# A change to a kernel

A Trainium2 kernel in raw Bass. Each change is traced through the code before it is run; then its result is given, and at the end why.

## The inputs

From the reference program:

~~~python
D_MODEL = 2048
BATCH = 1
SEQ = 256
DEPTH = 1
HEAD_DIM = 128
DIL_GROUPS = ((128, 1), (512, 4), (2048, 16))
HEADS_PER_DIL_GROUP = 4
N_HEADS_A = HEADS_PER_DIL_GROUP * len(DIL_GROUPS)
N_HEADS_B = 4
WIDTH_A = N_HEADS_A * HEAD_DIM
WIDTH_B = N_HEADS_B * HEAD_DIM
A_OUT = HEADS_PER_DIL_GROUP * HEAD_DIM
D_IN = 3 * WIDTH_A + 3 * WIDTH_B + 2 * D_MODEL
D_FF = 5632
CONV_WIDTH = 3
PLE_DIM = 256
BLOCK = 128
RMS_EPS = 1e-6
ALIBI_MAX = 8.0
N_Q_HEADS = 16
N_KV_HEADS = 2
HEAD_DIM_2 = 64
Q_PER_KV = N_Q_HEADS // N_KV_HEADS
WINDOW = 128
ATTN_WIDTH = N_Q_HEADS * HEAD_DIM_2
KV_WIDTH = N_KV_HEADS * HEAD_DIM_2
SSM_GROUP = 16
SSM_GROUPS = 32
SSM_WIDTH = SSM_GROUP * SSM_GROUPS
SSM_STATE = 64
DT_MIN = 0.001
DT_MAX = 0.1
IN_COLS = ATTN_WIDTH + 2 * KV_WIDTH + SSM_WIDTH + 2 * D_MODEL
NEG_BIG = -1e30
_drawn_inputs = setup_inputs
def setup_inputs(seed=0):
    out = dict(first_inputs(seed))
    for name, value in second_inputs(seed + 1).items():
        if name != "x":
            out[name + "_2"] = value
    return out
def setup_inputs(seed=0):
    import zlib
    import numpy as np
    out = dict(_drawn_inputs(seed))
    spreads = {}
    factors = {'conv_b': 6.741,
     'attn_norm_g_2': 8.0,
     'b_in_2': 8.0,
     'attn_sinks_2': 8.0,
     'ssm_a_re_2': 64.0,
     'ssm_a_im_2': 64.0,
     'ssm_log_dt_2': 64.0,
     'ssm_b_re_2': 64.0,
     'ssm_b_im_2': 64.0,
     'ssm_c_re_2': 64.0,
     'ssm_c_im_2': 64.0,
     'b_glu_2': 8.0,
     'ffn_norm_g_2': 5.733,
     'conv_b_2': 8.0,
     'final_norm_g_2': 7.775}
    for name, (base, spread) in spreads.items():
        noise = np.random.default_rng([zlib.crc32(name.encode()), seed]).standard_normal(out[name].shape)
        drawn = base * np.exp(spread * noise) if base else spread * noise
        out[name] = __import__('jax').numpy.asarray(drawn.astype(out[name].dtype))
    for name, factor in factors.items():
        out[name] = (out[name] * factor).astype(out[name].dtype)
    return out
~~~

## The kernel

This version passes the check below. Parts that the changes do not touch are left out, as marked.

~~~python
import math
from contextlib import ExitStack
import numpy as np
import concourse.bass as bass
from concourse import mybir
F32 = mybir.dt.float32
F32R = mybir.dt.float32r
I32 = mybir.dt.int32
ALU = mybir.AluOpType
ACT = mybir.ActivationFunctionType
AX = mybir.AxisListType
P = 128
TOK = 256
D = 2048
DT = D // P
FF = 5632
FT = FF // P
EPS = 1e-6
NEG = -1e30
PIECE_KT = 4
GROUP = 256
RING = 4
CROSSED = ((0, 0), (1, 0), (0, 1), (1, 1), (0, 2), (0, 3), (1, 2), (1, 3))
ACROSS = tuple((s, j) for j in range(4) for s in range(2))
DILATIONS = (1, 4, 16)
QA, KA, VA, QB, KB, VB, GATE_A, GATE_B = 0, 12, 24, 36, 40, 44, 48, 64
HEADS_A, HEADS_B = 12, 4
HEADS_2, KV_2, HD_2 = 16, 2, 64
Q2, K2, V2, U2, GATE_AT, GATE_SSM, PROJ2 = 0, 8, 9, 10, 14, 30, 46
STATE_TILES, STATE_BLOCK, STATE_RING, ROT_RING = 16, 4, 4, 3
ORDER_2 = [U2, U2 + 2, K2] + list(range(Q2, K2, 2)) + list(range(GATE_AT, PROJ2, 2))
LEAD = 4
# ... lines 33 to 42 left out
def which(place, count, n):
    return [u for u in range(count) if place(u) == n]
BLK = 384
TAB = {"dist0": (0, BLK), "dist1": (BLK, BLK), "dist2": (2 * BLK, BLK), "penb": (3 * BLK, BLK),
       "distw": (4 * BLK, BLK),
       "tri": (5 * BLK, P), "ident": (5 * BLK + P, P), "ones": (5 * BLK + 2 * P, P)}
TAB_COLS = 5 * BLK + 3 * P
SIN, COS, NEG_SIN = 0, 1, 2
STATE_IM, STATE_RE = 0, 1
# ... lines 52 to 59 left out
PAR_COLS = _at
class Stage:
    def __init__(self, name, slots, bodies, x, x_ready, evac):
        self.name, self.slots, self.bodies = name, slots, bodies
        self.x, self.x_ready, self.evac = x, x_ready, evac
        self.crossed, self.spare, self.late, self.hi_first = (), None, {}, None
        self.written_out = 1
        self.pieces = [-(-kt // PIECE_KT) for _, _, kt, _ in slots]
        self.ppb = sum(self.pieces)
        assert self.ppb % RING == 0
    def walk(self, first):
        crossed = self.crossed if first else ()
        return list(crossed) + [(s, j) for s, n in enumerate(self.pieces) for j in range(n) if (s, j) not in crossed]
    def through(self, i, s):
        if isinstance(i, int) and i == 0:
            return max(n for n, (at, _) in enumerate(self.walk(True)) if at == s) + 1
        return i * self.ppb + sum(self.pieces[:s + 1])
def place(stages):
    piece = group = 0
    done = {"act": 0, "dve": 0}
    owner, before, last = [], [], {}
    for st in stages:
        st.piece0, st.group0, st.evac0 = piece, group, done[st.evac]
        n = st.bodies * len(st.slots)
        for g in range(n):
# ... lines 85 to 88 left out
            last[at] = group + g
        piece += st.bodies * st.ppb
        group += n
    for st in stages:
        st.owner, st.before = owner, before
    return piece, group
def build(nc, a, out):
    with ExitStack() as ctx:
        def sb(name, shape, dt=F32, scope=ctx):
            return scope.enter_context(nc.sbuf_tensor(name, shape, dt))
        def sem(name):
            return ctx.enter_context(nc.semaphore(name))
# ... lines 101 to 127 left out
        def table(name):
            at, n = TAB[name]
            return tab[:, at:at + n]
        def param(name, j):
            return par[:, PAR[name][0] + j:PAR[name][0] + j + 1]
        def param_at(name, j):
            return par[:, bass.ds(PAR[name][0] + j, 1)]
        ident, ones, tri = table("ident"), table("ones"), table("tri")
        def over(kept, *buffers):
            with ExitStack() as scope:
                if kept:
                    sb(f"skip{len(names)}", [P, kept], scope=scope)
                names.append(kept)
                return [sb(*b, scope=scope) for b in buffers]
        names = []
        T = TOK
# ... lines 144 to 170 left out
        rot_dram = nc.dram_tensor("rot_kept", (STATE_TILES, P, 3 * TOK), F32, kind="Internal").ap()
        b_dram = nc.dram_tensor("b_kept", (STATE_TILES, 96, TOK), F32, kind="Internal").ap()
        c_dram = nc.dram_tensor("c_kept", (P, STATE_TILES * 64), F32, kind="Internal").ap()
        bank = [ctx.enter_context(nc.psum_tensor(f"bank{i}", [P, 512], F32)) for i in range(2)]
        ps_a = [ctx.enter_context(nc.psum_tensor(f"ps_a{i}", [P, 512], F32)) for i in range(2)]
        ps_t = [ctx.enter_context(nc.psum_tensor(f"ps_t{i}", [P, 512], F32)) for i in range(2)]
        ps_o = ctx.enter_context(nc.psum_tensor("ps_o", [P, 512], F32))
        ps_n = ctx.enter_context(nc.psum_tensor("ps_n", [P, 512], F32))
# ... lines 179 to 220 left out
        def cols(w, kt, x0, step, at=0):
            return (a[w], lambda i: i * (step // G * P) + at // G * P, kt, x0)
        def main_x(first):
            return lambda j: (split_ready, first + j + 1)
        act_x, f_x, p_x = (act_hi, act_lo), (f_hi, f_lo), (p_hi, p_lo)
        G = GROUP
        SPLIT = {}
        at = 0
# ... lines 229 to 239 left out
        st_in = Stage("in", pair("w_in"), QB // 4, act_x, main_x(SPLIT["mix"]), "dve")
        st_mix = Stage("mix", tiles("w_in", range(QB, QB + 36, 2)), 1, act_x, None, "dve")
        st_rest = Stage("rest", [cols("w_in", 16, 0, 2 * G, (QB + 36) * P), cols("w_in", 16, 0, 2 * G, (QB + 38) * P)],
                        2, act_x, None, "dve")
# ... lines 244 to 249 left out
        st_gate = Stage("ple_gate", pair("w_ple_gate"), 4, act_x, main_x(SPLIT["ple_gate"]), "act")
        st_in2 = Stage("in2", tiles("w_in_2", ORDER_2[:20]), 1, act_x, main_x(SPLIT["mix2"]), "dve")
        st_in2b = Stage("in2b", tiles("w_in_2", ORDER_2[20:21]), 1, act_x, None, "dve")
        st_glu = Stage("glu", [cols("w_glu_2", 4, 8, 0, k * G) for k in range(4)], 1, (x2_hi, x2_lo),
# ... lines 254 to 259 left out
        st_down2 = Stage("down2", quad("w_down_2", FT), 2, f_x, lambda j: (f_ready, 22 + 2 * j + 2), "dve")
        stages = [st_in, st_mix, st_rest, st_branch, st_out, st_up, st_down, st_ple, st_gate,
                  st_in2, st_in2b, st_glu, st_in2c, st_branch2, st_out2, st_up2, st_down2]
        for st in (st_up, st_gate, st_up2):
            st.crossed = CROSSED
# ... lines 265 to 270 left out
        st_gate.crossed, st_gate.hi_first = ACROSS, 16
        st_in2.crossed, st_in2.spare, st_in2.hi_first = ACROSS, ps_t, 24
        place(stages)
        def bodies(eng, st, body):
            for i in range(st.written_out):
                body(i, i == 0)
            if st.bodies > st.written_out:
                with eng.Fori(st.written_out, st.bodies) as i:
                    body(i, False)
        def bank_of(st, i, s):
            if st.spare and isinstance(i, int) and i == 0 and s < 2:
                return st.spare[s]
            return bank[(st.group0 + s) % 2]
        def with_epilogue(eng, st, piece, epilogue, beside=None, carried=None, carry_at=None, ahead=0, late=None):
            n = len(st.slots)
            def body(i, first):
                for at, (s, j) in enumerate(st.walk(first)):
                    if not (first and at < ahead):
                        piece(i, at, s)
                    if isinstance(i, int) and beside:
                        beside(i * st.ppb + at)
                    if first and carried and at == (min(3, st.pieces[0] - 1) if carry_at is None else carry_at):
                        carried()
                    if isinstance(i, int) and (late or st.late):
                        for e in (late or st.late).get(i * st.ppb + at, ()) if epilogue else ():
                            epilogue(*e)
                    elif j == min(3, st.pieces[s] - 1) and epilogue and not (first and s == 0):
                        epilogue(i if s else i - 1, (s - 1) % n)
            bodies(eng, st, body)
            return (lambda: epilogue(st.bodies - 1, n - 1)) if epilogue else None
        def stack_u(eng, m):
            k, rows = m % STATE_RING, slice(32 * (m % STATE_BLOCK), 32 * (m % STATE_BLOCK) + 32)
            at = m // STATE_BLOCK % 2
            for j, half in enumerate((u_hi, u_lo, u_hi)):
                eng.dma_start(u_stack[32 * j:32 * j + 32, k, :].bitcast(F32), half[rows, at, :].bitcast(F32)).then_inc(u_landed[k], 16)
        block = ctx.enter_context(nc.Block())
        @block.sync
        def _(sp):
            sp.dma_start(par[:, 0:DT], a["params"][:, 0:DT]).then_inc(first_landed, 16)
            for st in stages:
# ... lines 311 to 330 left out
                            sp.wait_ge(x_im_ready, m - ROT_RING + 1)
                        sp.wait_ge(rot_kept[m % 2], 16 * (m // 2 + 1))
                        sp.dma_start(rot[:, m % ROT_RING, :, :].rearrange("p i t -> p (i t)"), rot_dram[m, :, :]
                                     ).then_inc(rot_landed[m % ROT_RING], 16)
                    for m in which(at_stack, STATE_TILES, n):
                        if m < 2:
                            continue
                        sp.wait_ge(u_split, m // 8 + 1)
                        if m >= STATE_RING:
                            sp.wait_ge(v_ready, m - STATE_RING + 1)
                        stack_u(sp, m)
                def matrices(n):
                    for c in which(lambda c: at_chunk(c) - 3, 4, n):
                        sp.wait_ge(piece_used, st_down.piece0)
                        if c:
                            sp.wait_ge(b_split, c)
                        sp.dma_start(b_raw[0:96, :, :], a["bc_pad"][0:96, 4 * c:4 * c + 4, 0:TOK]).then_inc(b_raw_landed, 16)
                    if n == 20:
                        sp.dma_start(c_raw[:, :, :], a["bc_pad"][:, :, TOK:]).then_inc(c_raw_landed, 16)
                def body(i, first, st=st):
                    at_row = [col(i) if isinstance(i, int) else sp.snap(col(i)) for _, col, _, _ in st.slots]
                    for at, (s, j) in enumerate(st.walk(first)):
                        w, _, kt, _ = st.slots[s]
                        q = st.piece0 + i * st.ppb + at
                        k = at % RING
                        n = min(PIECE_KT, kt - j * PIECE_KT)
                        if not (first and st.piece0 + at < RING):
                            sp.wait_ge(lo_ready, q - RING + 1)
                            sp.sem_inc(slots_freed, 1)
                        c0 = j * PIECE_KT * GROUP
                        sp.dma_start(w_raw[:, k, 0:n, :].rearrange("p k n -> p (k n)"),
                                     w[bass.ds(at_row[s], P), c0:c0 + n * GROUP]).then_inc(raw_landed[k], 16)
                        if st is st_in2:
                            states(at)
                        if st is st_down:
                            matrices(i * st.ppb + at)
                        if st is st_in and first and 1 <= at < 4:
                            if at == 1:
                                sp.wait_ge(x_landed[0], 16)
                            sp.dma_start(hT[:, 4 * at:4 * at + 4, :], a["xT"][:, 4 * at:4 * at + 4, :]
                                         ).then_inc(x_landed[at], 16)
                        if st is st_in and first and at == 3:
                            sp.dma_start(par[:, DT:], a["params"][:, DT:]).then_inc(par_landed, 16)
                        if st is st_in and first and at == 5:
                            sp.dma_start(tab[:, :], a["tables"]).then_inc(tab_landed, 16)
                        if st is st_mix and at == 0:
                            sp.dma_start(pT[:, :, :], a["pT"]).then_inc(p_landed, 16)
                bodies(sp, st, body)
            for c in range(4):
                sp.wait_ge(split_ready, at + c + 1)
                sp.dma_start(out[:, 4 * c:4 * c + 4, :], hT[:, 4 * c:4 * c + 4, :]).then_inc(stored, 16)
            sp.wait_ge(stored, 64)
        @block.tensor
        def _(pe):
            def mm(o, l, r, start, stop):
                return pe.matmul(o, l, r, start=start, stop=stop, skip_group_check=True)
            def stream(st, beside=None):
                xh, xl = st.x
                def body(i, first):
                    for at, (s, j) in enumerate(st.walk(first)):
                        _, _, kt, x0 = st.slots[s]
                        ps = bank_of(st, i, s)
                        if j == 0 and isinstance(i, int):
                            before = st.before[st.group0 + i * len(st.slots) + s]
                            if before is not None:
                                eng, n = st.owner[before]
                                pe.wait_ge(evacuated[eng], n)
                        elif j == 0:
                            pe.wait_ge(evacuated[st.evac], st.evac0 + i * len(st.slots) + s - 1)
                        q = st.piece0 + i * st.ppb + at
                        k = at % RING
                        n = min(PIECE_KT, kt - j * PIECE_KT)
                        if first and s == 0 and st.hi_first is not None:
                            pe.wait_ge(hi_ready, q + 1)
                            for t in range(n):
                                if t % 2 == 0:
                                    pe.wait_ge(x_hi_ready, st.hi_first + 2 * j + t // 2 + 1)
                                for c in range(2):
                                    mm(ps[:, c * TOK:(c + 1) * TOK], w_hi[:, k, t, c * P:(c + 1) * P],
                                       xh[:, x0 + j * PIECE_KT + t, :], j == 0 and t == 0 and c == 0, False)
                            pe.wait_ge(lo_ready, q + 1)
                            for t in range(n):
                                for c in range(2):
                                    mm(ps[:, c * TOK:(c + 1) * TOK], w_lo[:, k, t, c * P:(c + 1) * P],
                                       xh[:, x0 + j * PIECE_KT + t, :], False, False)
                            pe.wait_ge(*st.x_ready(j))
                            for t in range(n):
                                for c in range(2):
                                    last = mm(ps[:, c * TOK:(c + 1) * TOK], w_hi[:, k, t, c * P:(c + 1) * P],
                                              xl[:, x0 + j * PIECE_KT + t, :], False, j == st.pieces[s] - 1 and t == n - 1)
                            last.then_inc(piece_used, 1)
                            if beside:
                                beside(at)
                            continue
                        if first and s == 0 and st.x_ready:
                            pe.wait_ge(*st.x_ready(j))
                        pe.wait_ge(hi_ready, q + 1)
                        for t in range(n):
                            x = x0 + j * PIECE_KT + t
                            for c in range(2):
                                o = ps[:, c * TOK:(c + 1) * TOK]
                                w = w_hi[:, k, t, c * P:(c + 1) * P]
                                mm(o, w, xh[:, x, :], j == 0 and t == 0 and c == 0, False)
                                mm(o, w, xl[:, x, :], False, False)
                        pe.wait_ge(lo_ready, q + 1)
                        for t in range(n):
                            x = x0 + j * PIECE_KT + t
                            for c in range(2):
                                last = mm(ps[:, c * TOK:(c + 1) * TOK], w_lo[:, k, t, c * P:(c + 1) * P],
                                          xh[:, x, :], False, j == st.pieces[s] - 1 and t == n - 1)
                        last.then_inc(piece_used, 1)
                        if isinstance(i, int) and beside:
                            beside(i * st.ppb + at)
                bodies(pe, st, body)
            def sum_squares(n):
                if n == 0:
                    pe.wait_ge(tab_landed, 16)
                if n == 2:
                    pe.wait_ge(quarters_added, 1)
                    mm(ps_n[:, 0:TOK], ones, eT[:, 0, :], True, False)
                    mm(ps_n[:, 0:TOK], ones, eT[:, 1, :], False, True).then_inc(sum_ready, 1)
                    return
                pe.wait_ge(sq_used, 8 * pooled(n) + 7)
                mm(ps_n[:, 0:TOK], ones, sq_sum(n)[:, 0, :], True, False)
                mm(ps_n[:, 0:TOK], ones, sq_sum(n)[:, 1, :], False, False)
                pe.wait_ge(sq_ready, 8 * pooled(n) + 8)
                mm(ps_n[:, 0:TOK], ones, sq_slot(n, 1)[:, 0, :], False, False)
                mm(ps_n[:, 0:TOK], ones, sq_slot(n, 1)[:, 1, :], False, True).then_inc(sum_ready, 1)
            def sums_beside(n):
                return lambda piece: sum_squares(n) if piece == {0: 7, 2: 9, 5: 3}[n] else None
            def turn_values(n):
                tile = (VA + 2 * n) if n < HEADS_A // 2 else VB + 2 * n - HEADS_A
                if n >= 2:
                    pe.wait_ge(v_kept, n - 1)
                for t in range(4):
                    last = pe.transpose(ps_t[n % 2][:, t * P:(t + 1) * P],
                                        proj1[:, tile + t // 2, (t % 2) * P:(t % 2) * P + P], ident)
                last.then_inc(v_turned, 1)
            def mixer_1(n):
                if n == 4:
                    pe.wait_ge(evacuated["dve"], st_mix.evac0)
                if n in (4, 5, 6):
                    turn_values(2 * n - 8)
                    turn_values(2 * n - 7)
                for u in which(at_unit, 8, n):
                    h, qt = u // 2, u % 2
                    if u:
                        pe.wait_ge(sc_read, u)
                    keys = P * (qt + 1)
                    for g in range(3):
                        o = ps_a[g // 2][:, (g % 2) * keys:(g % 2) * keys + keys]
                        last = mm(o, proj1[:, QA + 4 * g + h, qt * P:qt * P + P],
                                  proj1[:, KA + 4 * g + h, 0:keys], g != 1, g != 0)
                    last.then_inc(sc_ready, 1)
                for u in which(lambda u: at_unit(u) + 4, 8, n):
                    pe.wait_ge(p_norm, u + 1)
                    if u == 0:
                        pe.wait_ge(v_kept, 6)
                    for b in range(3 * (u % 2 + 1)):
                        last = pe.transpose(ps_t[b // 4][:, (b % 4) * P:(b % 4) * P + P],
                                            s_buf[:, u % 2, b * P:(b + 1) * P], ident)
                    last.then_inc(p_turned, 1)
                for u in which(lambda u: at_unit(u) + 6, 8, n):
                    h, qt = u // 2, u % 2
                    pe.wait_ge(pt_kept, u + 1)
                    if u:
                        pe.wait_ge(o_kept, u)
                    for b in range(3 * (qt + 1)):
                        g, kt = b // (qt + 1), b % (qt + 1)
                        last = mm(ps_o[:, 0:P], proj1[:, VA + 4 * g + h, kt * P:kt * P + P],
                                  pT_buf[:, b * P:(b + 1) * P], b == 0, b == 3 * (qt + 1) - 1)
# ... lines 502 to 521 left out
                for h in which(lambda h: at_stick(h) + 4, HEADS_B, n):
# ... lines 523 to 527 left out
                    mm(ps_t[0][:, TOK:BLK], tri, sp_b[:, TOK:BLK], False, True).then_inc(cum_ready, 1)
            def mixer_2(n):
                if n == 3:
                    sum_squares(4)
                for m in which(at_input, STATE_TILES, n):
                    ring = m % STATE_RING
                    pe.wait_ge(rows_landed[ring], 16 * (m // STATE_RING + 1))
                    pe.wait_ge(u_landed[ring], 48 * (m // STATE_RING + 1))
                    if m >= 2:
                        pe.wait_ge(v_read, m - 1)
                    u = u_stack[0:96, ring, :]
                    mm(ps_a[m % 2][:, 0:TOK], b_rows[0:96, ring, 0:P], u, True, True)
                    mm(ps_a[m % 2][:, TOK:], b_rows[0:96, ring, P:], u, False, True).then_inc(v_ready, 1)
                for m in which(lambda m: at_state(m) + 6, STATE_TILES, n):
                    k = m % STATE_BLOCK
                    if k == 0 and m:
                        pe.wait_ge(y_kept, m // STATE_BLOCK)
                    pe.wait_ge(x_ready, m + 1)
                    pe.wait_ge(x_im_ready, m + 1)
                    pe.wait_ge(cz_landed[k], 16 * (m // STATE_BLOCK + 1))
                    mm(ps_o[:, 0:TOK], cz[:, k, 0, :], xs[:, m % 2, 0, :], k == 0, False)
                    mm(ps_o[:, 0:TOK], cz[:, k, 1, :], xs[:, m % 2, 1, :], False, k == 3).then_inc(x_used, 1)
                if n == at_head(0) - 4:
                    pe.wait_ge(biased_ready, 3)
                    for t in range(2):
                        last = pe.transpose(ps_t[0][:, t * P:(t + 1) * P], proj2[:, V2, t * P:(t + 1) * P], ident)
                    last.then_inc(v_turned, 1)
                for h in which(at_head, HEADS_2, n):
                    if h == 0:
                        pe.wait_ge(pad_ready, 1)
                    else:
                        pe.wait_ge(sc_read, 8 + h)
                    pe.wait_ge(biased_ready, 4 + h // 4)
                    j, half = h // (HEADS_2 // KV_2), h % 2
                    q, k = proj2[:, Q2 + h // 2, :], kpad[:, j, half, :]
                    mm(ps_t[0][:, 0:P], q[:, 0:P], k[:, 0:P], True, True)
                    mm(ps_t[0][:, P:BLK], q[:, P:TOK], k, False, True).then_inc(sc_ready, 1)
                for h in which(lambda h: at_head(h) + 5, HEADS_2, n):
                    pe.wait_ge(p_norm, 8 + h + 1)
                    for b in range(3):
                        last = pe.transpose(ps_t[1][:, b * P:(b + 1) * P], s2_buf[:, h % 2, b * P:(b + 1) * P], ident)
                    last.then_inc(p_turned, 1)
                for h in which(lambda h: at_head(h) + 7, HEADS_2, n):
                    j, half = h // (HEADS_2 // KV_2), h % 2
                    if h == 0:
                        pe.wait_ge(pad_ready, 2)
                    pe.wait_ge(pt_kept, 8 + h + 1)
                    if half == 0 and h:
                        pe.wait_ge(o_kept, 8 + h // 2)
                    mm(ps_n[:, 0:P], vpad[:, j, half, 0, :], pT2_buf[:, 0:P], half == 0, half == 1)
                    mm(ps_n[:, P:TOK], vpad[:, j, half, 0, :], pT2_buf[:, P:2 * P], False, False)
                    last = mm(ps_n[:, P:TOK], vpad[:, j, half, 1, :], pT2_buf[:, 2 * P:BLK], False, half == 1)
                    if half:
                        last.then_inc(o_ready, 1)
            pe.wait_ge(zeros, 1)
            for _ in range(12):
                mm(ps_n[:, 0:TOK], rstd[:, 0:P], rstd[:, :], True, True)
            stream(st_in, sums_beside(0))
            stream(st_mix, mixer_1)
            stream(st_rest)
            stream(st_branch)
            stream(st_out)
            sum_squares(1)
            stream(st_up, sums_beside(2))
            stream(st_down)
            stream(st_ple, lambda piece: sum_squares(3) if piece == 0 else None)
            stream(st_gate)
            stream(st_in2, mixer_2)
            stream(st_in2b)
            stream(st_glu)
            stream(st_in2c)
            stream(st_branch2)
            stream(st_out2)
            stream(st_up2, sums_beside(5))
            stream(st_down2)
            sum_squares(6)
        @block.scalar
        def _(act):
            def hi(st):
                def piece(i, j, s):
                    q = st.piece0 + i * st.ppb + j
                    k = j % RING
                    n = min(PIECE_KT, st.slots[s][2])
                    act.wait_ge(raw_landed[k], 16 * (st.piece0 // RING + j // RING + 1) + i * (16 * st.ppb // RING))
                    if not (isinstance(i, int) and q < RING):
                        act.wait_ge(piece_used, q - RING + 1)
                    act.activation(w_hi[:, k, 0:n, :], w_raw[:, k, 0:n, :], ACT.Copy).then_inc(hi_ready, 1)
                return piece
            def ahead(st, pieces):
                for at in pieces:
                    hi(st)(0, at, st.walk(True)[at][0])
            def stream(st, epilogue=None, beside=None, carried=None, carry_at=None, ahead=0, late=None):
                return with_epilogue(act, st, hi(st), epilogue, beside, carried, carry_at, ahead, late)
            def whole(st, i, s):
                act.wait_ge(piece_used, st.piece0 + st.through(i, s))
            def square(n, j, k, src):
                if not (n == 0 and isinstance(j, int) and j < 2):
                    act.wait_ge(sq_used, 8 * pooled(n) + j - 1)
                act.activation(sq_slot(n, k), src, ACT.Square).then_inc(sq_ready, 1)
            def copy_to(st, dst, norm=None):
                def ep(i, s):
                    whole(st, i, s)
                    pair = i * len(st.slots) + s
                    ps = bank_of(st, i, s)[:, :].rearrange("p (c t) -> p c t", c=2)
                    if norm is not None:
                        square(norm, pair, s % 2, ps)
                    act.activation(dst[:, bass.ds(2 * pair, 2), :], ps, ACT.Copy).then_inc(evacuated["act"], 1)
                return ep
            def square_residual(st, n, done, done0):
                def ep(i, s):
                    pair = i * len(st.slots) + s
                    act.wait_ge(done, done0 + pair + 1)
                    square(n, pair, s % 2, hT[:, bass.ds(2 * pair, 2), :])
                return ep
            def root(n):
                act.wait_ge(sum_ready, n + 1)
                act.activation(rstd[:, :], ps_n[:, 0:TOK], ACT.Sqrt, bias=eps[:, 0:1],
                               scale=1.0 / D).then_inc(std_ready, 1)
            def round_up(n, c):
                ready, st, gain = {0: ((x_landed[c], 16), st_in, "g_mix_pre"),
                                   2: ((resid_ready, 2 * c + 1), st_up, "g_ffn_pre"),
                                   3: ((resid_ready, 8 + 2 * c + 2), st_gate, None),
                                   4: ((ple_used, 2 * c + 2), st_in2, "attn_norm_g_2"),
                                   5: ((evacuated["dve"], st_out2.evac0 + 2 * c + 2), st_up2, "ffn_norm_g_2")}[n]
                act.wait_ge(*ready)
# ... lines 653 to 667 left out
            def norm_beside(n):
                def beside(piece):
                    if piece < 4:
                        round_up(n, piece)
                    if n == 2 and piece < 4 or n == 0 and 4 <= piece < 8:
                        for j in (2 * (piece % 4), 2 * (piece % 4) + 1):
                            square(n, j, j % 2, hT[:, 2 * j:2 * j + 2, :])
                    if piece == (7 if n else 11):
                        root(n)
                return beside
            def open_gates(st):
                def ep(i, s):
                    n = (st.group0 - st_mix.group0) + i * len(st.slots) + s
                    if st is st_mix and s < 6:
                        return
                    act.wait_ge(evacuated["dve"], st_mix.evac0 + n + 1)
                    x = proj1[:, bass.ds(QB + 2 * n, 2), :]
                    act.activation(x, x, ACT.Tanh, scale=0.5).then_inc(gates_open, 1)
                return ep
            def add_bias(st):
                def ep(i, s):
                    tile = ORDER_2[{st_in2: 0, st_in2b: 20, st_in2c: 21}[st] + s]
                    gate = tile >= GATE_AT
                    act.wait_ge(evacuated["dve"], st.evac0 + s + 1)
                    for c in range(2):
                        x = proj2[:, tile + c, :]
                        if gate:
                            last = act.activation(x, x, ACT.Tanh, scale=0.5, bias=half_bias(tile + c - GATE_AT))
                        else:
                            last = act.activation(x, x, ACT.Identity, bias=param("b_in_2", tile + c))
                    last.then_inc(biased_ready, 1)
                return ep
            def mixer_1(n):
                scale = 1.0 / math.sqrt(P)
                for p in which(lambda p: LEAD + 4 + p // 2 if p < 6 else at_stick(0) + LEAD - 1, 8, n):
# ... lines 703 to 735 left out
                for h in which(lambda h: at_stick(h) + LEAD + 5, HEADS_B, n):
                    act.wait_ge(lw_ready, h + 1)
                    act.activation(t_b[:, :], lw_b[:, :], ACT.Exp).then_inc(w_ready, 1)
            def mixer_2(n, last_ple):
                if n < 4:
                    round_up(4, n)
# ... lines 742 to 780 left out
            def gelu_gate(st, base, func):
                def ep(i, s):
                    if s == 0:
                        return
                    act.wait_ge(evacuated["dve"], st.evac0 + 2 * i + 1)
                    if not (isinstance(i, int) and base + i == 0):
                        act.wait_ge(f_ready, base + i)
                    act.activation(gate_g[:, :, :], gate_y[:, :, :], func).then_inc(gate_act, 1)
                return ep
# ... lines 790 to 793 left out
            act.wait_ge(par_landed, 16)
            last = stream(st_mix, open_gates(st_mix), mixer_1)
            last = stream(st_rest, open_gates(st_rest), None, last)
            stream(st_branch, None, None, last)
# ... lines 798 to 805 left out
            def beside_up(piece):
                if piece in (5, 7):
                    round_up(2, (piece - 1) // 2)
                if piece in (7, 8):
                    for c in (2 * piece - 14, 2 * piece - 13):
                        x = slice(4 * c, 4 * c + 4)
                        act.activation(eT[:, x, :], hT[:, x, :], ACT.Square).then_inc(quarter_squared, 1)
                if piece == 13:
                    root(2)
# ... lines 815 to 846 left out
            def ple(i, s):
                whole(st_gate, i, s)
                n = i * 2 + s
                if not (isinstance(i, int) and n == 0):
                    act.wait_ge(ple_used, n)
                act.activation(sg[:, :, :], bank_of(st_gate, i, s)[:, :].rearrange("p (c t) -> p c t", c=2),
                               ACT.Sigmoid).then_inc(evacuated["act"], 1)
                if s or not isinstance(i, int) or i:
                    square(4, n - 1, (s - 1) % 2, hT[:, bass.ds(2 * n - 2, 2), :])
            last_ple = stream(st_gate, ple, lambda piece: round_up(3, piece - 2) if piece in (4, 5) else None, ahead=4)
            act.wait_ge(halved, 1)
            bias = add_bias(st_in2)
            stream(st_in2, bias, lambda n: mixer_2(n, last_ple), late={4 * s + 9: [(0, s)] for s in range(18)})
            def last_bias():
                bias(0, 18)
                bias(0, 19)
# ... lines 863 to 866 left out
            def glu(i, s):
                whole(st_glu, i, s)
                dst, func = (glu_v, ACT.Identity) if s < 2 else (glu_g, ACT.Sigmoid)
                for c in range(2):
                    last = act.activation(dst[:, 2 * (s % 2) + c, :],
                                          bank_of(st_glu, i, s)[:, c * TOK:(c + 1) * TOK],
                                          func, bias=param("b_glu_2", 2 * s + c))
                last.then_inc(evacuated["act"], 1)
# ... lines 875 to 884 left out
        def _(dve):
            def lo(st):
                def piece(i, j, s):
                    q = st.piece0 + i * st.ppb + j
                    k = j % RING
                    n = min(PIECE_KT, st.slots[s][2])
                    dve.wait_ge(hi_ready, q + 1)
                    dve.tensor_tensor(w_lo[:, k, 0:n, :], w_raw[:, k, 0:n, :], w_hi[:, k, 0:n, :].bitcast(F32),
                                      ALU.subtract).then_inc(lo_ready, 1)
                return piece
            def ahead(st, pieces):
                for at in pieces:
                    lo(st)(0, at, st.walk(True)[at][0])
            def stream(st, epilogue=None, beside=None, carried=None, carry_at=None, ahead=0):
                return with_epilogue(dve, st, lo(st), epilogue, beside, carried, carry_at, ahead)
            def whole(st, i, s):
                dve.wait_ge(piece_used, st.piece0 + st.through(i, s))
            def split(src, hi, lo):
                dve.tensor_copy(hi, src)
                dve.drain()
                return dve.tensor_tensor(lo, src, hi.bitcast(F32), ALU.subtract)
            def root(n):
                dve.wait_ge(std_ready, n + 1)
                dve.reciprocal(rstd[:, :], rstd[:, :])
                dve.drain()
            over_tokens = rstd[:, :].unsqueeze(1).to_broadcast([P, 2, TOK])
            def round_off(n, c):
                dve.wait_ge(x_hi_ready, {0: 0, 2: 8, 3: 16, 4: 24, 5: 32}[n] + 2 * c + 2)
                gain = {0: "g_mix_pre", 2: "g_ffn_pre", 3: None, 4: "attn_norm_g_2", 5: "ffn_norm_g_2"}[n]
                if gain is None:
                    x = slice(4 * c, 4 * c + 4)
                    dve.tensor_tensor(act_lo[:, x, :], hT[:, x, :], act_hi[:, x, :].bitcast(F32),
                                      ALU.subtract).then_inc(split_ready, 1)
                    return
                for t in range(4 * c, 4 * c + 4):
                    last = dve.scalar_tensor_tensor(out=act_lo[:, t, :], in0=hT[:, t, :], scalar=param(gain, t),
                                                    in1=act_hi[:, t, :].bitcast(F32), op0=ALU.mult, op1=ALU.subtract)
                last.then_inc(split_ready, 1)
            def round_off_beside(n, ahead=None):
                def beside(piece):
                    if piece < 3:
                        if ahead and piece < 2:
                            ahead(piece + 2)
                        round_off(n, piece + 1)
                    if piece == 7 and n != 3:
                        root(n)
                return beside
            def normed(src, n, c, parts=1):
                k = 4 // parts
                over = rstd[:, :].unsqueeze(1).to_broadcast([P, k, TOK])
                for at in range(0, 4, k):
                    x, t = slice(4 * c + at, 4 * c + at + k), tmp[:, c % 2, at:at + k, :]
                    dve.wait_ge(gained, 8 * n + 2 * c + (at + k) // 2)
                    dve.tensor_tensor(t, src[:, x, :], over, ALU.mult)
                    dve.drain()
                    dve.tensor_tensor(hT[:, x, :], hT[:, x, :], t, ALU.add).then_inc(resid_ready, k // 2)
            def scaled_to(st, dst, pair0=0):
                def ep(i, s):
                    whole(st, i, s)
                    t = (pair0 + i * len(st.slots) + s) * 2
                    dve.tensor_tensor(dst[:, bass.ds(t, 2), :],
                                      bank_of(st, i, s)[:, :].rearrange("p (c t) -> p c t", c=2),
                                      over_tokens, ALU.mult).then_inc(evacuated["dve"], 1)
                return ep
            def mixer_1(n):
                scale = 1.0 / math.sqrt(P)
                for u in which(lambda u: at_unit(u) + LEAD, 8, n):
# ... lines 952 to 986 left out
            MAG, ZR, ZI, NZR, NZI, POW = 1, 5, 6, 7, 8, 14
# ... lines 988 to 992 left out
                def ts(o, x, s1, s2, op0, op1=None):
                    dve.tensor_scalar(o, x, s1, s2, op0, op1) if op1 is not None else dve.tensor_scalar(o, x, s1, None, op0)
                    dve.drain()
                def tt(o, x, y, op):
                    dve.tensor_tensor(o, x, y, op)
                    dve.drain()
                def stt(o, x, s, y, op0, op1):
                    dve.scalar_tensor_tensor(out=o, in0=x, scalar=s, in1=y, op0=op0, op1=op1)
                    dve.drain()
# ... lines 1002 to 1087 left out
            def turn_tables(half):
# ... lines 1089 to 1109 left out
                if half:
                    last.then_inc(turns_ready, 1)
            def mixer_2(n):
                if n < 4:
                    round_off(4, n)
# ... lines 1115 to 1224 left out
            def conv(dst, ps, w, b, tile, half_tiles):
                for c in range(2):
                    x, y = ps[:, c * TOK:(c + 1) * TOK], dst[:, c, :]
                    dve.tensor_scalar(y, x, param_at(w, 2 * half_tiles + tile + c), param_at(b, tile + c), ALU.mult, ALU.add)
                for back in (1, 2):
                    dve.drain()
                    for c in range(2):
                        x, y = ps[:, c * TOK:(c + 1) * TOK - back], dst[:, c, back:]
                        last = dve.scalar_tensor_tensor(out=y, in0=x, scalar=param_at(w, (2 - back) * half_tiles + tile + c),
                                                        in1=y, op0=ALU.mult, op1=ALU.add)
                return last
            def scaled_pairs(st, at):
                def ep(i, s):
                    whole(st, i, s)
                    t = ORDER_2[at + s]
                    dve.tensor_tensor(proj2[:, t:t + 2, :], bank_of(st, i, s)[:, :].rearrange("p (c t) -> p c t", c=2),
                                      over_tokens, ALU.mult).then_inc(evacuated["dve"], 1)
                return ep
# ... lines 1243 to 1266 left out
            def add_to_residual(st):
                def ep(i, s):
                    whole(st, i, s)
                    h = hT[:, bass.ds((i * len(st.slots) + s) * 2, 2), :]
                    dve.tensor_tensor(h, h, bank_of(st, i, s)[:, :].rearrange("p (c t) -> p c t", c=2),
                                      ALU.add).then_inc(evacuated["dve"], 1)
                return ep
            def ple(i, s):
                n = i * 2 + s
                dve.wait_ge(evacuated["act"], st_gate.evac0 + n + 1)
                h = hT[:, bass.ds(2 * n, 2), :]
                dve.tensor_tensor(sg[:, :, :], sg[:, :, :], eT[:, bass.ds(2 * n, 2), :], ALU.mult)
                dve.drain()
                dve.tensor_tensor(h, h, sg[:, :, :], ALU.add).then_inc(ple_used, 1)
# ... lines 1281 to 1285 left out
            def beside_in(piece):
                if 1 <= piece < 4:
                    round_off(0, piece)
                if piece == 11:
                    root(0)
# ... lines 1291 to 1295 left out
            dve.tensor_scalar(half_b[:, :], par[:, at_b:at_b + PROJ2 - GATE_AT], 0.5, None, ALU.mult).then_inc(halved, 1)
            last = stream(st_mix, scaled_to(st_mix, proj1, QB // 2), mixer_1, last)
            dve.wait_ge(ob_kept, HEADS_B)
            split(proj1[:, QA:QA + 4, :], y_hi[:, 0:4, :], y_lo[:, 0:4, :]).then_inc(split_ready, 1)
# ... lines 1300 to 1347 left out
            def fed(c):
                normed(m2T, 1, c)
            def beside_ple(piece):
                if piece == 4:
                    root(3)
                if piece == 6:
                    fed(0)
# ... lines 1355 to 1359 left out
            def beside_gate(piece):
                if piece == 0:
                    fed(1)
                if piece == 1:
                    round_off(3, 1)
                if piece == 2:
                    fed(2)
                if piece == 3:
                    round_off(3, 2)
                    fed(3)
                if piece == 5:
                    round_off(3, 3)
            last_ple = stream(st_gate, ple, beside_gate, ahead=1)
            last = stream(st_in2, scaled_pairs(st_in2, 0), mixer_2)
            last = stream(st_in2b, scaled_pairs(st_in2b, 20), None, last)
            dve.wait_ge(y_act, 1)
            split(proj2[:, U2:U2 + 4, :], x2_hi[:, 8:12, :], x2_lo[:, 8:12, :]).then_inc(split_ready, 1)
            def beside_glu(piece):
                if piece in (1, 3):
                    c = piece // 2
                    if c == 0:
                        dve.wait_ge(o_kept, 16)
                    split(proj2[:, Q2 + 4 * c:Q2 + 4 * c + 4, :], x2_hi[:, 4 * c:4 * c + 4, :],
                          x2_lo[:, 4 * c:4 * c + 4, :]).then_inc(split_ready, 1)
            stream(st_glu, None, beside_glu, last)
            def gate_glu(piece):
                if piece == 2:
                    dve.wait_ge(evacuated["act"], st_glu.evac0 + 4)
                    dve.tensor_tensor(glu_v[:, :, :], glu_v[:, :, :], glu_g[:, :, :], ALU.mult)
                    dve.drain()
                    split(glu_v[:, :, :], x2_hi[:, 12:16, :], x2_lo[:, 12:16, :]).then_inc(split_ready, 1)
# ... lines 1391 to 1393 left out
            def up_beside(piece):
                if piece < 4:
                    round_off(5, piece)
                if piece == 2:
                    last_out()
                    dve.drain()
                if piece == 7:
                    root(5)
# ... lines 1402 to 1412 left out
        def _(pool):
# ... lines 1414 to 1444 left out
            def imaginary(n):
                pool.wait_ge(scans_ready, n + 1)
                pool.drain()
                pool.tensor_tensor(turn_t[:, :, :], scn[:, :, :], rot[:, n % ROT_RING, COS:NEG_SIN + 1, :], ALU.mult)
                pool.drain()
                if n >= 2:
                    pool.wait_ge(x_used, n - 1)
                pool.tensor_tensor(xs[:, n % 2, 1, :], turn_t[:, STATE_IM, :], turn_t[:, STATE_RE, :], ALU.subtract).then_inc(x_im_ready, 1)
            def add_gained(n, src, gain, st, beside=None):
                def scale(j):
                    pool.wait_ge(evacuated["act"], st.evac0 + j + 1)
                    for t in (2 * j, 2 * j + 1):
                        last = pool.tensor_scalar(src[:, t, :], src[:, t, :], param(gain, t), None, ALU.mult)
                    last.then_inc(gained, 1)
                    if beside:
                        beside(j)
                add_squares(n, scale)
            add_squares(0)
            add_gained(1, mT, "g_mix_post", st_out)
            def turned(j):
                first, end = {2: (0, 5), 3: (5, 10), 4: (10, 16)}.get(j, (0, 0))
                for n in range(first, end):
                    rotations(n)
# ... lines 1468 to 1478 left out
    def put(name, v):
        at, n = TAB[name]
        t[:, at:at + n] = v
# ... lines 1482 to 1493 left out
    def put(name, x, rows=1):
        at, n = PAR[name]
        t[:, at:at + n] = np.asarray(x).reshape(rows * n // rows, P).T
# ... lines 1497 to 1505 left out
def padded(v):
    bc = np.zeros((P, STATE_TILES, 2 * P + 64), np.float32)
    for i, part in enumerate(("re", "im")):
        vb, vc = np.asarray(v[f"ssm_b_{part}_2"])[0], np.asarray(v[f"ssm_c_{part}_2"])[0]
        for g in range(32):
            ch, st = 16 * (g % 2), 64 * (g % 2)
            for j in range(3):
                bc[32 * j + ch:32 * j + ch + 16, g // 2, i * P + st:i * P + st + 64] = vb[g].T
            bc[st:st + 64, g // 2, 2 * P + 32 * i + ch:2 * P + 32 * i + ch + 16] = vc[g].T
    return bc
def grouped(w):
    rows, n = w.shape
    return np.ascontiguousarray(w.reshape(rows // P, P, n // GROUP, GROUP).transpose(2, 1, 0, 3)).reshape(
        n // GROUP * P, rows // P * GROUP)
WEIGHTS = ["w_in", "w_branch_a", "w_branch_b", "w_out", "w_up", "w_down", "w_ple_in", "w_ple_gate",
           "w_in_2", "w_glu_2", "w_branch_attn_2", "w_branch_ssm_2", "w_out_2", "w_up_2", "w_down_2"]
def kernel(**inputs):
    import concourse.bacc as bacc
    from concourse.bass_utils import run_bass_kernel_spmd
    def turned(x, tiles):
        return np.ascontiguousarray(np.asarray(x).reshape(TOK, tiles, P).transpose(2, 1, 0))
# ... lines 1527 to 1531 left out
    a = {k: nc.dram_tensor(f"in_{k}", v.shape, mybir.dt.from_np(v.dtype), kind="ExternalInput").ap()
         for k, v in arrays.items()}
    out = nc.dram_tensor("out_T", (P, DT, TOK), F32, kind="ExternalOutput").ap()
# ... lines 1535 to 1539 left out
~~~

## The check

Each version is built for the chip and then run in the instruction-level simulator with its race detector on. The run must end, and the outputs must be finite and agree with the reference within bounds. A version can fail by a data race, a semaphore race, a deadlock, NaN or inf, wrong values, a read of memory that it has not written, or a refusal by the build. The simulator fills memory that was never written with NaN and refuses most reads of bytes that still belong to an earlier tile.

## Change 1, to the kernel above

~~~diff
--- before.py
+++ after.py
@@ -384,7 +384,7 @@
         def _(pe):
             def mm(o, l, r, start, stop):
                 return pe.matmul(o, l, r, start=start, stop=stop, skip_group_check=True)
-            def stream(st, beside=None):
+            def stream(st, beside=None, inside=None):
                 xh, xl = st.x
                 def body(i, first):
                     for at, (s, j) in enumerate(st.walk(first)):
@@ -408,6 +408,8 @@
                                 for c in range(2):
                                     mm(ps[:, c * TOK:(c + 1) * TOK], w_hi[:, k, t, c * P:(c + 1) * P],
                                        xh[:, x0 + j * PIECE_KT + t, :], j == 0 and t == 0 and c == 0, False)
+                            if inside and at:
+                                inside(at - 1)
                             pe.wait_ge(lo_ready, q + 1)
                             for t in range(n):
                                 for c in range(2):
@@ -432,6 +434,8 @@
                                 w = w_hi[:, k, t, c * P:(c + 1) * P]
                                 mm(o, w, xh[:, x, :], j == 0 and t == 0 and c == 0, False)
                                 mm(o, w, xl[:, x, :], False, False)
+                        if inside and at:
+                            inside(at - 1)
                         pe.wait_ge(lo_ready, q + 1)
                         for t in range(n):
                             x = x0 + j * PIECE_KT + t
@@ -442,6 +446,8 @@
                         if isinstance(i, int) and beside:
                             beside(i * st.ppb + at)
                 bodies(pe, st, body)
+                if inside:
+                    inside(st.ppb - 1)
             def sum_squares(n):
                 if n == 0:
                     pe.wait_ge(tab_landed, 16)
@@ -583,7 +589,7 @@
             for _ in range(12):
                 mm(ps_n[:, 0:TOK], rstd[:, 0:P], rstd[:, :], True, True)
             stream(st_in, sums_beside(0))
-            stream(st_mix, mixer_1)
+            stream(st_mix, None, mixer_1)
             stream(st_rest)
             stream(st_branch)
             stream(st_out)
@@ -592,7 +598,7 @@
             stream(st_down)
             stream(st_ple, lambda piece: sum_squares(3) if piece == 0 else None)
             stream(st_gate)
-            stream(st_in2, mixer_2)
+            stream(st_in2, None, mixer_2)
             stream(st_in2b)
             stream(st_glu)
             stream(st_in2c)
~~~

### Trace

1. The hunks, in order.
 - Hunk 1: `stream` on the tensor queue takes `inside`.
 - Hunk 2: in the `hi_first` branch, `inside(at - 1)` runs between the `w_hi`·`xh` matmuls and the `lo_ready` wait.
 - Hunk 3: the same in the ordinary branch, after the `xh` and `xl` matmuls.
 - Hunk 4: `inside(st.ppb - 1)` after `bodies`.
 - Hunks 5 and 6: `mixer_1` and `mixer_2` go from `beside` to `inside`. They touch ps_a, ps_t, ps_o, ps_n and semaphores such as `sc_ready`, `p_turned`, `v_ready`, `x_used`, `v_turned`, `sum_ready`.

2. Is every index still run once? Both stages have `bodies` 1, so `i` is 0 and `at` is a Python integer. At 0 nothing runs; at 1 `inside(0)`; at 40 `inside(39)`; at the last, `inside(ppb - 2)`; after the body, `inside(ppb - 1)`. For st_in2, 20 slots of 4 pieces give 0..79. The `continue` of the `hi_first` branch comes after its own call, so pieces 2, 4, 6 of ACROSS also make theirs. Coverage is complete and ascending.

3. Is an accumulation broken by matmuls now placed in mid-piece? The stream's target is `bank[...]`, or ps_t for slots 0 and 1 of st_in2. The mixer's targets are ps_a, ps_t, ps_o, ps_n. The Trainium skill's PSUM page says a starting matmul clears bits only in its own bank's quadrants, so only ps_t could collide. In `mixer_2` the first printed ps_t use is the V2 transpose behind `biased_ready, 3`. `add_bias` for slots 0 and 1 waits `evac0 + 1` and `evac0 + 2`, and only then is `biased_ready` raised, so those slots have been evacuated. `sum_squares(4)`, now within piece 4, writes ps_n, which is not a stream bank.

4. Did the high matmuls of piece n+1 lean on a wait made in mixer step n? They read w_hi behind `hi_ready, q + 1`. In st_in2, slot 0 waits `x_hi_ready`, 24 + 2j + t//2 + 1 (29 and 30 at j = 2), and `x_ready(j)` before its low operand. Slot 1 follows slot 0's same j in ACROSS. A new bank is taken behind `evacuated[eng]`. st_mix has no x wait, and its x was waited for in st_in. Nothing is borrowed from the mixer.

5. Did another engine infer a finished mixer step from `piece_used`? Previously piece n+1's increment came after step n; it still does, since `last.then_inc(piece_used, 1)` follows the low matmuls, which follow `inside(n)`. The TensorE page states that matmuls start and complete in program order, so that inference is kept.

6. Can step n now wait for ever? Its new prerequisites are `hi_ready` for n+1 and, where j == 0, an evacuation. ScalarE must therefore leave its own index n without needing step n. It runs `hi(n+1)` after its `beside(n)` and epilogue. In `mixer_1`, values 0 and 1 are turned at step 4 and handled by ScalarE at `LEAD + 4 + p // 2` = 8, four pieces later; units are read at `at_unit(u) + LEAD` by VectorE. Piece 8's hi needs piece 4 used, which precedes `inside(4)`; `inside(4)` newly needs only hi of piece 5. No cycle there.

7. Does the evacuation wait close a loop? Slot s takes its bank at piece 4s and needs slot s-2, which VectorE evacuates at index 4s-1 after its `beside(4s-1)`. VectorE's printed unit work at that index belongs to step 4s-5, issued within piece 4s-4. It is already issued, and the loop is open.

8. Consumer waits the other way: `inside(n)` waits `p_norm`, `pt_kept`, `biased_ready`. ScalarE and VectorE can reach index n+4 once piece n is used. `piece_used` for n is raised before `inside(n)` exactly as it was before `beside(n)`, so the same reach remains. `biased_ready` 3 comes at ScalarE index 4·2+9 = 17, after VectorE's evacuation at 15.

9. SP: `states(n)` waits `v_ready, m - STATE_RING + 1`, that is, tile m-4's step k, and now needs raw piece k+1 issued. It was issued if k ≤ n-1. `at_stack`, `at_input` and parts of `states` are left out. Likewise the index of root 4 in `mixer_2` on ScalarE is left out; printed roots sit four after their sums (7 and 11, 9 and 13, 3 and 7). These stay open and are not counted as faults.

10. Stage end: `inside(ppb - 1)` precedes the next `stream` call, as before. Its waits need only engines whose pieces are done or fed by used ones.

11. No fault is found in the printed lines. The riskiest change is the mixer waiting behind piece n+1's `hi_ready`; the four-piece lead, with `piece_used` for n raised beforehand, closes it. The forecast is a pass, with a deadlock through an unseen schedule as the remaining risk.

Verdict before the run: it passes the check (chance of passing: 86 in 100).

### Result

The version passed the check. It also gave the right result on a Trainium2 chip.

## Why change 1 passed

A near version deadlocked:

~~~text
DeadlockException: Deadlock detected!
simulate(): machine quiescent with 43 timeline(s) still parked — deadlock:
  core 0 I-1215: parked on SemWait { wait: SyncWait { sync_type: semaphore, id: 115, ant_name: Some("lo_ready"), wait_mode: sem_ge_imm, wait_value: Some(521), wait_reg: None }, receive_overhead_ns: 0 }
  core 0 I-17989: parked on SemWait { wait: SyncWait { sync_type: semaphore, id: 128, ant_name: Some("sum_ready"), wait_mode: sem_ge_imm, wait_value: Some(5), wait_reg: None }, receive_overhead_ns: 8 }
[cut]
~~~

From that version to this one:

~~~diff
--- before.py
+++ after.py
@@ -409,4 +409,6 @@
                                     mm(ps[:, c * TOK:(c + 1) * TOK], w_hi[:, k, t, c * P:(c + 1) * P],
                                        xh[:, x0 + j * PIECE_KT + t, :], j == 0 and t == 0 and c == 0, False)
+                            if inside and at:
+                                inside(at - 1)
                             pe.wait_ge(lo_ready, q + 1)
                             for t in range(n):
~~~

The place where this could most easily have broken is the coverage of mixer steps. In `st_in2`, `hi_first` is 24 and the walk starts with ACROSS, so pieces 0, 2, 4 and 6 belong to slot 0 and take the branch that ends in `continue`. A call placed only in the ordinary branch would never make `inside(1)`, `inside(3)` and `inside(5)`. The two lines `if inside and at:` / `inside(at - 1)` in the `hi_first` branch make them, so steps 0 to 79 each run once. `st_mix` has no `hi_first` and is not exposed.

The near version lacks exactly those two lines. `mixer_2(3)` holds `if n == 3: sum_squares(4)`, which issues the `sum_ready` increment that `root(4)` needs through `act.wait_ge(sum_ready, n + 1)`. The message shows a wait on `sum_ready` for 5 that never ends, which fits. The other parked wait, `lo_ready` at 521, is likely downstream: with no root, VectorE stalls and makes no more low parts. The message names neither engine.

The rule comes from the code: every index whose step raises a semaphore must be visited, whichever branch of the piece loop its call falls in. The chip run gave the right result.

The trace in hindsight. The forecast was right. Step 2 decided it: it noted that "the `continue` of the `hi_first` branch comes after its own call, so pieces 2, 4, 6 of ACROSS also make theirs", which are the calls the near version omits. Step 6's list of new prerequisites is incomplete: in pieces 2, 4 and 6 of `st_in2`, `inside(at - 1)` now also comes after that piece's `x_hi_ready` waits; the pass shows that this did no harm. Step 3 places `sum_squares(4)` in piece 4, which takes that branch, but the trace did not link the two; step 11 ranked the `hi_ready` wait as riskier instead. Step 9 left open `at_stack`, `at_input`, parts of `states` and the place of root 4; the pass settles that none of them deadlocks in the simulator. Steps 6 and 7 leaned partly on left-out `mixer_1` and `place` lines.

To carry over. When per-piece work is moved into the body of a loop that has a branch ending in `continue`, list which indices take each branch and check that every step that raises a semaphore is still called once.
